# A change to a kernel

A Trainium2 kernel in raw Bass. Each change is traced through the code before it is run; then its result is given, and at the end why.

## The inputs

From the reference program:

~~~python
D_MODEL = 2048
BATCH = 1
SEQ = 256
DEPTH = 1
CHUNK = 64
RET_WIDTH = D_MODEL // 2
RET_HEADS = 8
RET_HEAD_DIM = RET_WIDTH // RET_HEADS
SSM_WIDTH = D_MODEL - RET_WIDTH
SSM_GROUP = 16
SSM_GROUPS = SSM_WIDTH // SSM_GROUP
SSM_STATE = 64
D_FF = -(-8 * D_MODEL // (3 * 256)) * 256
IN_WIDTH = 4 * RET_WIDTH + SSM_WIDTH
ROPE_BASE = 10000.0
EPS = 1e-6
kernel_name = "hybrid_retention_s5_block"
_drawn_inputs = setup_inputs
def setup_inputs(seed: int = 0) -> dict:
    key = jax.random.key(seed)
    ks = jax.random.split(key, 24)
    f32 = jnp.float32
    L = DEPTH
    def nrm(k, shape, scale):
        return jax.random.normal(k, shape, f32) * scale
    def gain(k, shape):
        return 1.0 + 0.02 * jax.random.normal(k, shape, f32)
    n = jnp.arange(SSM_STATE, dtype=f32)
    return {
        "x": nrm(ks[0], (BATCH, SEQ, D_MODEL), 1.0),
        "norm_mix_g": gain(ks[1], (L, D_MODEL)),
        "w_in": nrm(ks[2], (L, D_MODEL, IN_WIDTH), D_MODEL ** -0.5),
        "ret_gn_g": gain(ks[3], (L, RET_WIDTH)),
        "ssm_a_re": -0.5 + 0.01 * nrm(ks[4], (L, SSM_GROUPS, SSM_STATE), 1.0),
        "ssm_a_im": math.pi * n + 0.01 * nrm(ks[5], (L, SSM_GROUPS, SSM_STATE), 1.0),
        "ssm_log_dt": jax.random.uniform(ks[6], (L, SSM_GROUPS), f32, math.log(1e-3), math.log(1e-1)),
        "ssm_b_re": nrm(ks[7], (L, SSM_GROUPS, SSM_STATE, SSM_GROUP), (2 * SSM_GROUP) ** -0.5),
        "ssm_b_im": nrm(ks[8], (L, SSM_GROUPS, SSM_STATE, SSM_GROUP), (2 * SSM_GROUP) ** -0.5),
        "ssm_c_re": nrm(ks[9], (L, SSM_GROUPS, SSM_GROUP, SSM_STATE), (2 * SSM_STATE) ** -0.5),
        "ssm_c_im": nrm(ks[10], (L, SSM_GROUPS, SSM_GROUP, SSM_STATE), (2 * SSM_STATE) ** -0.5),
        "ssm_d": nrm(ks[11], (L, SSM_WIDTH), 1.0),
        "ssm_w_glu": nrm(ks[12], (L, SSM_WIDTH, SSM_WIDTH), SSM_WIDTH ** -0.5),
        "ssm_b_glu": nrm(ks[13], (L, SSM_WIDTH), 0.01),
        "ssm_out_g": gain(ks[14], (L, SSM_WIDTH)),
        "w_out": nrm(ks[15], (L, D_MODEL, D_MODEL), D_MODEL ** -0.5),
        "norm_ffn_g": gain(ks[16], (L, D_MODEL)),
        "w_gate": nrm(ks[17], (L, D_MODEL, D_FF), D_MODEL ** -0.5),
        "w_up": nrm(ks[18], (L, D_MODEL, D_FF), D_MODEL ** -0.5),
        "w_down": nrm(ks[19], (L, D_FF, D_MODEL), D_FF ** -0.5),
        "norm_final_g": gain(ks[20], (D_MODEL,)),
    }
def setup_inputs(seed=0):
    import zlib
    import numpy as np
    out = dict(_drawn_inputs(seed))
    spreads = {}
    factors = {'norm_mix_g': 2.801,
     'ret_gn_g': 54.652,
     'ssm_a_re': 200.0,
     'ssm_b_glu': 45.616,
     'ssm_out_g': 100.96,
     'norm_ffn_g': 18.974,
     'norm_final_g': 23.685,
     'ssm_a_im': 44.008,
     'ssm_log_dt': 45.848,
     'ssm_b_re': 61.48,
     'ssm_b_im': 60.192,
     'ssm_c_re': 60.696,
     'ssm_c_im': 61.384}
    for name, (base, spread) in spreads.items():
        noise = np.random.default_rng([zlib.crc32(name.encode()), seed]).standard_normal(out[name].shape)
        drawn = base * np.exp(spread * noise) if base else spread * noise
        out[name] = __import__('jax').numpy.asarray(drawn.astype(out[name].dtype))
    for name, factor in factors.items():
        out[name] = (out[name] * factor).astype(out[name].dtype)
    return out
~~~

## The kernel

This version passes the check below. Parts that the changes do not touch are left out, as marked.

~~~python
from contextlib import ExitStack
import numpy as np
import concourse.bass as bass
from concourse import mybir
P = 128
D_MODEL = 2048
SEQ = 256
TOK = SEQ // P
CHUNK = 64
HEADS = 8
HEAD_DIM = 128
RET_W = D_MODEL // 2
GROUPS, STATE, CH = 64, 64, 16
D_FF = -(-8 * D_MODEL // (3 * 256)) * 256
IN_W = 5 * RET_W
KB = D_MODEL // P
NCOL = 512
# ... lines 18 to 22 left out
RAW = 4
SPL = 4
CK = 2 * NCOL
GRP = KB // 2
# ... lines 27 to 33 left out
FFN0 = SSM0 + N_OUT
FG = D_FF // NCOL
# ... lines 36 to 42 stand in the diff
B_P2, B_P3, B_P4, B_P5, B_P1, B_P6, B_P7 = range(7)
COMBO_AT = tuple(FFN0 + 3 + 3 * c for c in range(4))
RING = 6
# ... lines 46 to 51 left out
VEC_COLS = 128
# ... lines 53 to 92 left out
GLU_ORDER = ((0, 0), (1, 0), (0, 1), (1, 1), (2, 0), (2, 1), (3, 0), (3, 1))
# ... lines 94 to 98 left out
COLS_MOVED = 3
PAIRS = [(a, b) for a in range(4) for b in range(4)]
# ... lines 101 to 108 left out
def build(nc, A, out):
# ... lines 110 to 121 left out
    def sem(name):
        return ctx.enter_context(nc.semaphore(name))
    with ctx:
# ... lines 125 to 127 left out
        actA_hi = sb("actA_hi", [P, 8, SEQ], F32R)
        actA_lo = sb("actA_lo", [P, 8, SEQ], F32R)
# ... lines 130 to 136 stand in the diff
                    [("state", [P, GROUPS, NCH], F32), ("swapped", [P, GROUPS, NCH], F32)],
                    [("below_kT", [P, GROUPS, NCH], F32), ("kT", [P, HEADS, SEQ], F32)],
                    [("warm", [P, NCOL], F32)])
        x2, state, swapped, kT, warm = (m[k] for k in ("x2", "state", "swapped", "kT", "warm"))
        m = overlay([("qT", [P, HEADS, SEQ], F32)], [("ff_turned", [P, 4, TOK, 4, 32], F32), ("ff_moved", [P, TOK, 4, 4, 32], F32)], [("u_tok", [P, TOK, 1024], F32)],
# ... lines 142 to 144 left out
        ff_turned, ff_moved = m["ff_turned"], m["ff_moved"]
# ... lines 146 to 149 left out
        s_mixed = [[m["sA_hi"][:, i] for i in range(2)], [m["sA_lo"][:, i] for i in range(2)]]
# ... lines 151 to 161 left out
        v, sg, uT, x_tok, g_final, mix_lo = (m[k] for k in ("v", "sg", "uT", "x_tok", "g_final", "mix_lo"))
        cos, sin, y1 = (cosA, m["cosB"]), (sinA, m["sinB"]), m["y1"]
        m = overlay(
# ... lines 165 to 168 left out
             ("wb1", [P, BG, LOC, CH], F32), ("wb2", [P, BG, LOC, CH], F32)],
            [("x_in", [P, X_IN], F32)],
# ... lines 171 to 179 stand in the diff
        vec = x_in[:, 0:N_VEC]
        par = x_in[:, PAR_COL:PAR_COL + 3 * GROUPS].rearrange("p (a g) -> p a g", a=3)
        wb = [m[k] for k in ("wb0", "wb1", "wb2")]
        y1T_parts = ((y1A_hi, y1A_lo), (y1B_hi, y1B_lo))
        m = overlay(
            [("b_im", [P, GROUPS, CH], F32), ("above_b_im", [P, 2, GROUPS, CH], F32), ("b_re", [P, GROUPS + 1, CH], F32),
# ... lines 186 to 194 stand in the diff
        sb("to_128", [P, 16])
# ... lines 196 to 199 left out
            [("sB_hi", [P, 2, 4, P], F32R), ("sB_lo", [P, 2, 4, P], F32R)],
# ... lines 201 to 206 stand in the diff
                    [("raw_more", [P, 2, CK], F32)])
# ... lines 208 to 226 left out
        ps = ctx.enter_context(nc.psum_tensor("ps", [P, 8, NCOL], F32))
# ... lines 228 to 230 left out
        d_raw = [sem(f"d_raw{i}") for i in range(RING)]
        d_xT = [sem(f"d_xT{i}") for i in range(KB // 2)]
        d_uTst = [sem(f"d_uTst{i}") for i in range(2)]
        d_u = [sem(f"d_u{i}") for i in range(2)]
        d_xtok = [sem(f"d_xtok{i}") for i in range(TOK)]
        d_b, d_c = sem("d_b"), sem("d_c")
        d_swap_back = [sem(f"d_swap_back{i}") for i in range(2)]
        d_dec = [sem(f"d_dec{i}") for i in range(2)]
        d_ktab = [sem(f"d_ktab{i}") for i in range(TBUF)]
        d_kst = [sem(f"d_kst{i}") for i in range(2)]
        d_rope, d_dsk, d_ident, d_xres, d_gfin, d_out = (sem(n) for n in (
            "d_rope", "d_dsk", "d_ident", "d_xres", "d_gfin", "d_out"))
        names = (
            "first_high high_done low_done pe_done xh_ready xl_ready proj_free dve_step pool_step angles_ready turn_step decays_ready scanned state_ready "
            "const_ready warm_ready table_ready c_ready ss_ready rstd_mix_ready rstd_ssm_ready rstd_ffn_ready rstd_fin_ready dt_ready trig_in_ready "
# ... lines 246 to 258 stand in the diff
        def x_cols(kb):
            first = VEC_COLS + SEQ * kb + (3 * GROUPS if kb >= 2 else 0)
            return slice(first, first + SEQ)
        def in_col(n):
            return IN_COLS[n // GRP]
        def chunk_source(n):
# ... lines 265 to 267 left out
            elif n < RET0:
                pair, half_ = GLU_ORDER[n - GLU0]
# ... lines 270 to 285 left out
        def h2_column(c, part):
            if c < 2:
                return (actA_hi, actA_lo)[part][:, 4 * c:4 * c + 4]
            return (h2B_hi, h2B_lo)[part][:, 4 * c - 8:4 * c - 4]
        def count(turn, each, n):
            return n if turn is None else turn * each + n
        def mixed_at(c):
# ... lines 293 to 301 stand in the diff
            return (actB_hi, actB_lo)[part][:, kb - 8, :]
# ... lines 303 to 310 left out
        def landed(c, turn=None):
            before = 16 * (LOOP0 // RAW) if c % RING < RAW else 0
# ... lines 313 to 330 left out
        def move(eng, pairs, turned, moved, landed):
            for a, b in pairs:
                eng.dma_start(moved[32 * b:32 * b + 32, :, a].rearrange("p t k j -> p t (k j)"),
                              turned[32 * a:32 * a + 32, b].rearrange("p t k j -> p t (k j)")).then_inc(landed, 16)
        @block.sync
        def _(sp):
# ... lines 337 to 348 left out
            def before(n):
# ... lines 350 to 389 left out
            def down(j, c):
                col, k = divmod(c - 2 * GRP, 2)
# ... lines 392 to 398 left out
            def turn(j, last=False):
                for c in range(RING, TURN + RING):
                    sp.wait_ge(S["low_done"], j * TURN + (LOOP0 + c - RING + 1))
                    if c < TURN:
                        refill(c, gate_up(j, c) if c < 2 * GRP else down(j, c))
                    elif last:
                        refill(c, down(j + 1, c - TURN + 2 * GRP))
                    else:
                        refill(c, gate_up(j + 1, c - TURN))
                    if last and c == TURN + RING - 4:
                        sp.wait_ge(S["turned"], COLS_MOVED + FG)
                        move(sp, PAIRS[0:8], ff_turned, ff_moved, d_last)
# ... lines 411 to 413 left out
            sp.wait_ge(S["mix_free"], 1 + NM * (FG - 1))
# ... lines 415 to 423 left out
        def _(act):
            def high(n):
                act.wait_ge(d_raw[n % RAW], 16 * (n // RAW + 1))
                if n >= SPL:
                    act.wait_ge(S["pe_done"], n - SPL + 1)
                if n == 0:
                    nc.scalar.activation(w_hi[:, 0, 0:NCOL], raw[:, 0, 0:NCOL], ACT.Copy).then_inc(S["first_high"], 1)
                    nc.scalar.activation(w_hi[:, 0, NCOL:], raw[:, 0, NCOL:], ACT.Copy).then_inc(S["high_done"], 1)
                    return
                nc.scalar.activation(w_hi[:, n % SPL], raw[:, n % RAW], ACT.Copy).then_inc(S["high_done"], 1)
            def loop_high(c, turn=None, at=slice(0, CK)):
                act.wait_ge(*landed(c, turn))
                act.wait_ge(S["pe_done"], count(turn, TURN, LOOP0 + c - SPL + 1))
                nc.scalar.activation(w_hi[:, c % SPL, at], raw_of(c)[:, at], ACT.Copy).then_inc(S["high_done"], 1)
            def mix_high(c, turn=None):
                q = mixed_at(c)
                for half_, step in ((slice(0, 2), 1), (slice(2, 4), 3)):
                    act.wait_ge(S["mix_step"], count(turn, 3 * NM, 3 * q + step))
                    if turn is not None and step == 1:
                        act.wait_ge(S["mix_free"], count(turn, NM, q))
                    nc.scalar.activation(mix_hi[:, q % 2, half_], mix[:, half_], ACT.Copy).then_inc(S["mix_high"], 1)
            def pair_high(c, turn=None):
                loop_high(c, turn)
                if mixed_pair(c):
                    loop_high(c + 1, turn, slice(NCOL, CK))
                    mix_high(c, turn)
                else:
# ... lines 451 to 459 stand in the diff
                    nc.scalar.activation(act_block(kb, 0), x_in[:, x_cols(kb)], ACT.Copy, scale=vec[:, V_MIX + kb:V_MIX + kb + 1]
# ... lines 461 to 463 left out
            nc.scalar.activation(half[:, 0:1], warm[:, 0:1], ACT.Copy).then_inc(S["table_ready"], 1)
            def ret_out(p):
                act.wait_ge(S["head_mm"], 2 * p + 2)
                nc.scalar.activation(ret[:, 2 * p:2 * p + 2].rearrange("p h s -> p (h s)"), ps[:, 7],
                                     ACT.Copy).then_inc(S["out_free"], 1)
# ... lines 469 to 490 left out
            def side(n):
# ... lines 492 to 511 left out
                if 0 <= evac < len(IN_COLS):
# ... lines 513 to 517 left out
                    for t in range(TOK):
                        src = ps[:, 2 * (gi % 2) + t]
                        scale = rstd[:, R_MIX, t:t + 1]
                        half_ = (c % 2) * NCOL
# ... lines 522 to 541 left out
                for b in range(NB):
# ... lines 543 to 563 left out
                    if n == V_AT[b] + 4:
# ... lines 565 to 567 left out
                        sums = ps[:, 7, 0:2 * P].rearrange("p (a s) -> p a s", a=2)
# ... lines 569 to 627 left out
            def y1T_out(r):
                h, part = divmod(r, 2)
# ... lines 630 to 637 left out
            def glu_pair(p):
                act.wait_ge(S["pe_done"], GLU0 + GLU_END[p])
# ... lines 640 to 643 left out
            def glu_half(q):
                act.wait_ge(S["zT_ready"], q + 1)
                nc.scalar.activation(sqT[:, 4 * q:4 * q + 4], zT[:, 4 * q:4 * q + 4], ACT.Square
                                     ).then_inc(S["sqT_ready"], 1)
                for c in range(4):
                    c8 = 4 * q + c
                    nc.scalar.activation(actB_hi[:, c8], zT[:, c8], ACT.Copy,
                                         scale=vec[:, V_OUTG + c8:V_OUTG + c8 + 1]).then_inc(S["ssm_hi"], 1)
# ... lines 652 to 658 left out
            def h2_high(c):
# ... lines 660 to 662 left out
                else:
                    act.wait_ge(S["h2_mm"], c + 1 - COLS_MOVED)
                for k in range(4):
                    kb = 4 * c + k
# ... lines 667 to 673 stand in the diff
                    nc.scalar.activation(sqT[:, 0:2].rearrange("p a s -> p (a s)"),
                                         x2[:, t, NCOL * c:NCOL * (c + 1)], ACT.Square,
                                         accum_out=ss4[:, 0, c, t:t + 1]).then_inc(S["x2_sq"], 1)
# ... lines 677 to 685 left out
            def silu_first():
                act.wait_ge(S["pe_done"], FFN0 + GRP)
                for t in range(TOK):
                    nc.scalar.activation(ff_act[:, t], ps[:, t], ACT.Silu, scale=rstd[:, R_FFN, t:t + 1]
                                         ).then_inc(S["silu_ready"], 1)
            def first_product(j):
                act.wait_ge(S["mix_free"], j * NM + (NM + 1))
                act.wait_ge(S["mix_low"], j * NM + NM)
                nc.scalar.activation(mix[:, 0], ps[:, B_P1], ACT.Copy).then_inc(S["p1_ready"], 1)
            def silu(j):
                act.wait_ge(S["turned"], j + (COLS_MOVED + 1))
                act.wait_ge(S["sum_step"], j * 4 + 4)
# ... lines 698 to 703 stand in the diff
                                     ).then_inc(S["ffT_hi_ready"], 1)
            act.wait_ge(S["rstd_ffn_ready"], 1)
            silu_first()
            for n in range(FFN0 + GRP + 4, LOOP0):
                high(n)
                for c in range(4):
                    if n == COMBO_AT[c] + 2:
# ... lines 711 to 723 stand in the diff
                        silu(j)
                    if c == GRP + SPL + 3:
                        ffT_high(j + 1)
                    if last and c == 2 * GRP + 9:
                        act.wait_ge(d_last, MOVED // 2)
# ... lines 729 to 735 stand in the diff
                loop_high(TURN + c, FG - 2)
            for i, (t, at) in enumerate(LAST_ORDER):
                act.wait_ge(S["last_added"], i + 1)
# ... lines 739 to 752 left out
        def _(dve):
# ... lines 754 to 763 left out
            def loop_low(c, turn=None, at=slice(0, CK)):
                dve.wait_ge(S["high_done"], count(turn, TURN, LOOP0 + c + 1))
                tt(w_lo[:, c % SPL, at], raw_of(c)[:, at], w_hi[:, c % SPL, at].bitcast(F32), ALU.subtract
                   ).then_inc(S["low_done"], 1)
# ... lines 768 to 964 left out
            def y1_low(q):
                dve.wait_ge(S["y1T_hi_ready"], q + 1)
                hi, lo = y1T_parts[q]
                tt(lo[:], y1T[:, 4 * q:4 * q + 4], hi[:].bitcast(F32), ALU.subtract).then_inc(S["y1T_lo_ready"], 1)
            def glu_half(q):
                dve.wait_ge(S["sig_ready"], 4 * q + 4)
                at = slice(4 * q, 4 * q + 4)
                tt(zT[:, at], zT[:, at], y1T[:, at], ALU.mult).then_inc(S["zT_ready"], 1)
                dve.wait_ge(S["ssm_hi"], 4 * q + 4)
                dve.wait_ge(S["zT_ready"], q + 1)
                for c in range(4 * q, 4 * q + 4):
                    gain_low(actB_lo[:, c], zT[:, c], V_OUTG + c, actB_hi[:, c]).then_inc(S["ssm_lo"], 1)
# ... lines 977 to 982 left out
            def h2_low(c):
                for k in range(4):
                    kb = 4 * c + k
                    if k % 2 == 0:
                        dve.wait_ge(S["h2_hi"], kb + 2)
                    gain_low(col_block(h2(kb, 1), c), turned_col(c, k), V_FFN + kb, col_block(h2(kb, 0), c)
                             ).then_inc(S["h2_lo"], 1)
            def out_col_ret(c):
                if c == 0:
                    dve.wait_ge(d_xres, 16)
# ... lines 993 to 1008 stand in the diff
                for t in range(TOK):
                    last = stt(ff_act[:, t], ps[:, 4 + t], rstd[:, R_FFN, t:t + 1], ff_act[:, t], ALU.mult, ALU.mult)
                last.then_inc(S["ff_ready"], 1)
            def ff(count):
                dve.wait_ge(S["silu_ready"], count * 2)
                for t in range(TOK):
                    last = stt(ff_act[:, t], mix[:, 2 * t + 1], rstd[:, R_FFN, t:t + 1], ff_act[:, t], ALU.mult, ALU.mult)
                last.then_inc(S["ff_ready"], 1)
            def h_column(c):
# ... lines 1018 to 1042 stand in the diff
                dve.wait_ge(*landed(c + 1, turn))
                if c % TURN // 2 != MIXED[0]:
                    dve.wait_ge(S["mix_low"], count(turn, NM, q))
                elif turn is not None:
                    dve.wait_ge(S["ff_ready"], turn + 2)
                blocks = raw_pairs[c // 2 % (RING // 2)].rearrange("p s (b n) -> p (s b) n", b=2)
                b11, b21, b12 = (blocks[:, i] for i in range(3))
                tt(mix[:, 0:2], b12.unsqueeze(1).to_broadcast([P, 2, NCOL]), blocks[:, 0::3], ALU.subtract
                   ).then_inc(S["mix_step"], 1)
                dve.wait_ge(S["mix_step"], count(turn, 3 * NM, 3 * q + 1))
                tt(mix[:, 2], b11, mix[:, 1], ALU.subtract).then_inc(S["mix_step"], 1)
                dve.wait_ge(S["mix_step"], count(turn, 3 * NM, 3 * q + 2))
                tt(mix[:, 3], b21, mix[:, 2], ALU.subtract).then_inc(S["mix_step"], 1)
            def mix_low(c, turn=None):
                q = mixed_at(c)
                dve.wait_ge(S["mix_high"], count(turn, 2 * NM, 2 * q + 2))
                tt(mix_lo[:, q % 2], mix[:], mix_hi[:, q % 2].bitcast(F32), ALU.subtract).then_inc(S["mix_low"], 1)
            def first_sums(j):
                dve.wait_ge(S["p1_ready"], j + 1)
                tt(mix[:, 1], ps[:, B_P6], mix[:, 0], ALU.add).then_inc(S["sum_step"], 1)
                dve.wait_ge(S["sum_step"], j * 4 + 1)
                tt(mix[:, 2], ps[:, B_P7], mix[:, 1], ALU.add).then_inc(S["sum_step"], 1)
            def last_sums(j):
                dve.wait_ge(S["pe_done"], j * TURN + (LOOP0 + 2 * GRP))
                dve.wait_ge(S["sum_step"], j * 4 + 2)
                tt(mix[:, 1::2], mix[:, 1:3], ps[:, B_P5].unsqueeze(1).to_broadcast([P, 2, NCOL]), ALU.add
                   ).then_inc(S["sum_step"], 1)
                dve.wait_ge(S["sum_step"], j * 4 + 3)
                tt(mix[:, 0:3], ps[:, B_P2:B_P4 + 1], mix[:, 0:3], ALU.add).then_inc(S["sum_step"], 1)
            def turn_blocks(count, moved):
                dve.wait_ge(S["ff_ready"], count)
                if moved is not None:
                    dve.wait_ge(d_moved, moved)
                else:
                    dve.wait_ge(d_cols[2], MOVED // 2)
# ... lines 1078 to 1084 stand in the diff
                    dve.wait_ge(d_cols[c - 2], MOVED // 2)
                    dve.wait_ge(d_cols_pool[c - 2], MOVED // 2)
                turned_blocks(col_turned[c % 2], x2[:, :, NCOL * c:NCOL * (c + 1)])
            def turned_blocks(to, x):
                for t in range(TOK):
                    last = nc.vector.transpose(to[:, :, t].rearrange("p b k j -> p k b j"),
                                               x[:, t].rearrange("p (k b j) -> p k b j", k=4, b=4))
                last.then_inc(S["turned"], 1)
            def ffT_low(count):
# ... lines 1094 to 1105 stand in the diff
                if n == 6:
                    angles()
# ... lines 1108 to 1149 left out
                if n == RET0 + SQUARES_AT:
                    dve.wait_ge(S["sqT_ready"], 2)
                    for k in (4, 2):
                        if k < 4:
                            dve.wait_ge(S["sq_added"], 1)
                        tt(sqT[:, 0:k], sqT[:, 0:k], sqT[:, k:2 * k], ALU.add).then_inc(S["sq_added"], 1)
                if n == RET0 + SQUARES_AT + 5:
                    dve.wait_ge(S["ssq_mm"], 1)
                    ts(ss[:, R_SSM], ps[:, 4, 0:TOK], 1 / RET_W, EPS, ALU.mult, ALU.add).then_inc(S["ssq_ready"], 1)
# ... lines 1159 to 1184 left out
            def pair_low(c, turn=None):
                loop_low(c, turn)
                if mixed_pair(c):
                    loop_low(c + 1, turn, slice(NCOL, CK))
                    mix_low(c, turn)
                else:
                    loop_low(c + 1, turn)
            pair_low(0)
            mix_sums(2)
# ... lines 1194 to 1201 stand in the diff
                        mix_sums(c, j)
                    pair_low(c, j)
                d = 2 * GRP
                loop_low(d, j)
                ffT_low(j + 1)
                loop_low(d + 1, j)
                first_sums(j)
                last_sums(j)
# ... lines 1210 to 1242 stand in the diff
            turn(FG - 2, last=True)
# ... lines 1244 to 1250 stand in the diff
            def gain_col(col):
                at = slice(NCOL * col, NCOL * (col + 1))
                dve.wait_ge(S["last_added"], 2 * col + 2)
                tt(x_gain[:, :, at], x2[:, :, at], g_final[:, at].unsqueeze(1).to_broadcast([P, TOK, NCOL]),
                   ALU.mult).then_inc(S["gain_done"], 1)
            def add_part(i):
# ... lines 1257 to 1263 stand in the diff
                t, at = LAST_ORDER[i]
                dve.wait_ge(S["last_added"], i + 1)
                tt(x_gain[:, t, at], x2[:, t, at], g_final[:, at], ALU.mult).then_inc(S["gain_done"], 1)
# ... lines 1267 to 1297 left out
        def _(pool):
# ... lines 1299 to 1374 left out
            pool.wait_ge(S["ssq_ready"], 1)
            rsqrt(rstd[:, R_SSM], ss[:, R_SSM], S["rstd_ssm_ready"])
            for c in range(COLS_MOVED):
                pool.wait_ge(S["turned"], c + 1)
                if c == 2:
                    pool.wait_ge(S["h2_lo"], 4)
                move(pool, PAIRS[8:], col_turned[c % 2], col_moved[c % 2], d_cols_pool[c])
            for c in range(1, 4):
                pool.wait_ge(S["x2_sq"], 2 * c + 2)
                link(tt(ss4[:, 0, 0], ss4[:, 0, 0], ss4[:, 0, c], ALU.add))
            link(ts(ss[:, R_FFN], ss4[:, 0, 0], 1 / D_MODEL, EPS, ALU.mult, ALU.add))
            rsqrt(rstd[:, R_FFN], ss[:, R_FFN], S["rstd_ffn_ready"])
# ... lines 1387 to 1392 stand in the diff
            pool.wait_ge(d_last_pool, MOVED // 2)
            nc.gpsimd.drain()
            pool.wait_ge(S["fin_sq"], 4)
            mean = ss[:, R_FIN]
            link(tt(mean, ss4[:, 1, 0], ss4[:, 1, 1], ALU.add))
            link(ts(mean, mean, 1.0, EPS, ALU.mult, ALU.add))
            for t in range(TOK):
                one = slice(t, t + 1)
# ... lines 1401 to 1411 left out
        def _(pe):
# ... lines 1413 to 1417 left out
            def column_chunk(n, s, blocks, banks, first, last, frees=None):
                parts = [(k, t, slice(NCOL * k, NCOL * (k + 1)), slice(P * t, P * (t + 1))) for k in range(2) for t in range(TOK)]
# ... lines 1420 to 1426 left out
                ins.then_inc(S["pe_done"], 1)
            def chunk_by_kinds(n, blocks, banks, first, last):
                s = n % SPL
                parts = [(k, t, slice(NCOL * k, NCOL * (k + 1)), slice(P * t, P * (t + 1))) for k in range(2) for t in range(TOK)]
# ... lines 1431 to 1461 left out
            def plain_unit(u, s, fresh, done):
                (a11, a12), (a21, a22) = tokens(u, 0), tokens(u, 1)
                s3, s5 = ([s_plain[part][PLAIN.index(u)][:, i] for part in range(2)] for i in range(2))
                hi, lo = w_blocks(w_hi, s), w_blocks(w_lo, s)
# ... lines 1466 to 1471 left out
            def mixed_unit(u, s, q, turn, fresh, done):
# ... lines 1473 to 1479 left out
                hi, lo = ([x[:, q % 2, b] for b in range(4)] for x in (mix_hi, mix_lo))
# ... lines 1481 to 1587 left out
            def y_batch(b):
# ... lines 1589 to 1596 left out
                for a in range(2):
                    first = y_half(b).start + P * a
# ... lines 1599 to 1607 left out
            def y1_transposes(r):
                h, part = divmod(r, 2)
# ... lines 1610 to 1631 left out
            def channel_squares():
                pe.wait_ge(S["const_ready"], 1)
                pe.wait_ge(S["sq_added"], 2)
                pe.wait_ge(S["ret_lo"], 4)
                for t in range(TOK):
                    for k in range(2):
# ... lines 1638 to 1644 stand in the diff
                        at = (k % 2) * SEQ + t * P
                        col = P * (4 * c + k)
                        ins = tr(ps[:, 4 + 2 * (c % 2) + k // 2, at:at + P], x2[:, t, col:col + P], ident[:])
                ins.then_inc(S["h2_mm"], 1)
            def ff_transposes(count, bank=4):
                pe.wait_ge(S["ff_ready"], count)
# ... lines 1651 to 1699 left out
            for n in range(GLU0, RET0):
                pair, half_ = GLU_ORDER[n - GLU0]
                if half_ == 0:
                    if pair < 2:
                        pe.wait_ge(S["proj_free"], 18 + 2 * pair)
                    else:
                        pe.wait_ge(S["sig_ready"], 2 * (pair - 1))
                pe.wait_ge(S["y1T_lo_ready"], 1 + half_)
                ready(n)
                for k in range(4):
                    hi, lo = (x[:, k] for x in y1T_parts[half_])
                    for j in range(2):
                        at = slice(SEQ * k + P * j, SEQ * k + P * (j + 1))
                        o = ps[:, 2 * (pair % 2) + j, 0:SEQ]
                        first, last = half_ == 0 and k == 0, half_ == 1 and k == 3
                        mm(o, w_hi[:, n % SPL, at], hi, start=first, stop=False)
                        mm(o, w_hi[:, n % SPL, at], lo, start=False, stop=False)
                        ins = mm(o, w_lo[:, n % SPL, at], hi, start=False, stop=last)
                ins.then_inc(S["pe_done"], 1)
                side(n)
            for n in range(RET0, FFN0):
# ... lines 1721 to 1727 stand in the diff
                    pe.wait_ge(S["ret_lo"], 2 * i + 2)
                if part == 1 and c == 0 and i == 0:
                    pe.wait_ge(S["ssm_lo"], 8)
                ready(n)
                column_chunk(n, n % SPL, act_pair(8 * part + 2 * i), 2 * (c % 2), i == 0, i == 3)
                side(n)
# ... lines 1734 to 1742 stand in the diff
                column_chunk(n, n % SPL, h2_pair(2 * i), 4 * up, i == 0, i == GRP - 1,
                             frees="mix_free" if n == LOOP0 - 1 else None)
                side(n)
            def turn(j):
                shared, own = {B_P2, B_P3, B_P4, B_P5}, {B_P1, B_P6, B_P7}
                for u in range(GRP):
                    c = 2 * u
                    fresh = (shared if u == 0 else set()) | (own if u == MIXED[0] else set())
                    done = (shared if u == GRP - 1 else set()) | (own if u == MIXED[-1] else set())
                    if u == 0:
# ... lines 1753 to 1759 stand in the diff
                    else:
                        plain_unit(u, (LOOP0 + c) % SPL, fresh, done)
                for c in range(2 * GRP, TURN):
                    col, k = divmod(c - 2 * GRP, 2)
                    if c == 2 * GRP:
                        pe.wait_ge(S["ffT_lo_ready"], j + 1)
# ... lines 1766 to 1772 stand in the diff
            turn(FG - 2)
# ... lines 1774 to 1780 stand in the diff
                column_chunk(None, i % SPL, ff_pair(ffE_hi, ffE_lo, 2 * k), 6 - 2 * (col % 2), k == 0, k == 1)
            for i, (t, cols) in enumerate(LAST_ORDER[4:]):
                tok = slice(P * t, P * (t + 1))
                col, start = divmod(cols.start, NCOL)
                width = cols.stop - cols.start
                if i == 0:
                    pe.wait_ge(S["last_added"], 2)
# ... lines 1788 to 1818 left out
def kernel(**inputs):
# ... lines 1820 to 1827 left out
    def cols(name):
# ... lines 1829 to 1861 left out
~~~

## The check

Each version is built for the chip and then run in the instruction-level simulator with its race detector on. The run must end, and the outputs must be finite and agree with the reference within bounds. A version can fail by a data race, a semaphore race, a deadlock, NaN or inf, wrong values, a read of memory that it has not written, or a refusal by the build. The simulator fills memory that was never written with NaN and refuses most reads of bytes that still belong to an earlier tile. The race detector takes semaphore waits and drains, with what follows from them, as order. Queue order serves between TensorE's matmuls and transposes, except in the row-tile case below; on another engine it does not order a compute instruction's write after an earlier compute instruction's read, whatever the distance. It also counts as data races, when nothing orders them, two engines on one PSUM bank and 32-partition quadrant, reads included; two matmuls from different row tiles of one tiling mode into one bank and quadrant; and two Pool instructions in which different Q7 cores both read or both write the same 16 partitions, the cores being counted from each operand's start partition. A wait on an engine's compute instruction covers its earlier compute instructions. Most reads of SBUF or PSUM bytes last written under another tensor's name are refused, padding included.

## Change 1, to the kernel above

~~~diff
--- before.py
+++ after.py
@@ -36,7 +36,7 @@
 LOOP0 = FFN0 + 2 * GRP
 TURN = 3 * GRP
 TAIL0 = LOOP0 + TURN * (FG - 1)
-UNITS = "CSCSSCSC"
+UNITS = "CSSSCSSC"
 MIXED = tuple(u for u in range(GRP) if UNITS[u] == "S")
 PLAIN = tuple(u for u in range(GRP) if UNITS[u] == "C")
 NM = len(MIXED)
@@ -130,7 +130,9 @@
         m = overlay(
             [("actB_hi", [P, 8, SEQ], F32R), ("actB_lo", [P, 8, SEQ], F32R)],
             [("ffT_hi", [P, 4, SEQ], F32R), ("ffT_lo", [P, 4, SEQ], F32R), ("ff_act", [P, TOK, NCOL], F32), ("h_sum", [P, 4, SEQ], F32)],
+            [("below_col_a", [P, 3 * 1024], F32), ("col_a", [P, TOK, NCOL], F32)],
         )
+        col_a = m["col_a"]
         actB_hi, actB_lo, ffT_hi, ffT_lo, ff_act, h_sum = (
             m[k] for k in ("actB_hi", "actB_lo", "ffT_hi", "ffT_lo", "ff_act", "h_sum"))
         m = overlay([("x2", [P, TOK, D_MODEL], F32)],
@@ -171,9 +173,10 @@
             [("below_y1B_hi_room", [P, VEC_COLS], F32), ("y1B_hi", [P, 4, SEQ], F32R), ("y1B_lo", [P, 4, SEQ], F32R), ("between", [P, 8, SEQ], F32),
              ("y1A_hi", [P, 4, SEQ], F32R), ("y1A_lo", [P, 4, SEQ], F32R)],
             [("below_h2B_hi_room", [P, VEC_COLS], F32), ("h2B_hi", [P, 8, SEQ], F32R), ("h2B_lo", [P, 8, SEQ], F32R),
-             ("sC_hi", [P, 4, 2, P], F32R), ("sC_lo", [P, 4, 2, P], F32R)],
+             ("sC_hi", [P, 3, 2, P], F32R), ("sC_lo", [P, 3, 2, P], F32R), ("sD_hi", [P, 4, P], F32R), ("sD_lo", [P, 4, P], F32R)],
         )
-        s_plain = [[m["sC_hi"][:, i] for i in range(4)], [m["sC_lo"][:, i] for i in range(4)]]
+        s_last = m["sD_hi"], m["sD_lo"]
+        s_plain = [[m[name][:, i] for i in range(len(PLAIN))] for name in ("sC_hi", "sC_lo")]
         y1A_hi, y1A_lo, y1B_hi, y1B_lo, cl, k_tab, decays, wb_t, x_in, h2B_hi, h2B_lo = (
             m[k] for k in ("y1A_hi", "y1A_lo", "y1B_hi", "y1B_lo", "cl", "k_tab", "decays", "wb_t", "x_in",
                            "h2B_hi", "h2B_lo"))
@@ -186,9 +189,11 @@
              ("c", [P, 2, GROUPS, CH], F32), ("pr", [P, LOC + 1, GROUPS], F32), ("pi", [P, LOC + 1, GROUPS], F32)],
             [("qs", [P, TOK, NCOL], F32), ("qr", [P, TOK, NCOL], F32), ("rot", [P, TOK, NCOL], F32)],
             [("zT", [P, 8, SEQ], F32), ("sqT", [P, 8, SEQ], F32), ("y1T", [P, 8, SEQ], F32)],
-            [("mix_hi", [P, 2, 4, NCOL], F32R), ("mix", [P, 4, NCOL], F32), ("s_sum", [P, 6, P], F32)],
+            [("mix_hi", [P, 2, 4, NCOL], F32R), ("mix", [P, 4, NCOL], F32), ("s_sum", [P, 8, P], F32)],
+            [("below_col_b", [P, 3 * 2048], F32), ("col_b", [P, TOK, NCOL], F32)],
             [("x_gain", [P, TOK, D_MODEL], F32)],
         )
+        col_out = (col_a, m["col_b"])
         mix_hi, mix, s_sum = (m[k] for k in ("mix_hi", "mix", "s_sum"))
         b_im, b_re, c_tab, pr, pi = (m[k] for k in ("b_im", "b_re", "c", "pr", "pi"))
         qs, qr, rot, zT, sqT, y1T, x_gain = (m[k] for k in ("qs", "qr", "rot", "zT", "sqT", "y1T", "x_gain"))
@@ -201,6 +206,8 @@
         )
         for part, x in enumerate((m["sB_hi"], m["sB_lo"])):
             s_mixed[part] += [x[:, i] for i in range(2)]
+        for part in range(2):
+            s_mixed[part].append(s_last[part][:])
         wbT, dec, sT = (m[k] for k in ("wbT", "dec", "sT"))
         cl_slots = [cl[:, i] for i in range(CBUF)] + [m["cl_extra"][:]]
         m = overlay([("cl_t", [P, BG, LOC + 1, CH], F32), ("kst", [P, 2, 2, KPAD * CH], F32)],
@@ -246,13 +253,14 @@
             "trig_ready pow_ready uT_mm u_copied cl_ready wb_ready wb0_ready wb_mm k_mm wbT_ready "
             "kpsum_free kst_ready r8_ready b_pad_ready v_mm v_free qr_ready qk_mm qk_free score_mm sT_ready head_mm out_free "
             "bn_ready rret_ready ret_ready retT_mm ret_hi ret_lo y_mm y1_ready zero_ready vt_ready vT_mm y1T_mm y1T_ready y1T_hi_ready y1T_lo_ready sig_ready "
-            "zT_ready sqT_ready ssm_hi ssm_lo sq_added ssq_mm ssq_ready cols_added last_added h2_mm h2_hi h2_lo x2_sq silu_ready ff_ready "
+            "zT_ready sqT_ready ssm_hi ssm_lo sq_added ssq_mm ssq_ready col_done last_added h2_mm h2_hi h2_lo x2_sq silu_ready ff_ready "
             "turned ffT_mm ffT_hi_ready ffT_lo_ready fin_sq gain_done fin_ready fin1_ready last_mm "
             "h_summed s_summed s_hi s_lo mix_step mix_high mix_low mix_free p1_ready sum_step"
         ).split()
         d_moved = sem("d_moved")
         d_cols = [sem(f"d_cols{i}") for i in range(COLS_MOVED)]
         d_cols_pool = [sem(f"d_cols_pool{i}") for i in range(COLS_MOVED)]
+        d_added = [sem(f"d_added{i}") for i in range(2)]
         d_last, d_last_pool = sem("d_last"), sem("d_last_pool")
         S = {n: sem(n) for n in names}
         block = ctx.enter_context(nc.Block())
@@ -293,9 +301,14 @@
             return NM * (c // TURN) + MIXED.index(c % TURN // 2)
         def mixed_pair(c):
             return c % TURN < 2 * GRP and c % TURN // 2 in MIXED
-        def column_combos(c):
-            one = 2 * c if 2 * c in MIXED else 2 * c + 1
-            return MIXED.index(one), PLAIN.index(4 * c + 1 - one), one - 2 * c
+        def combo_parts(c):
+            first, parts = 0, []
+            for u in (2 * c, 2 * c + 1):
+                width = 4 if u in MIXED else 2
+                to = [s_mixed[part][MIXED.index(u)] if u in MIXED else s_plain[part][PLAIN.index(u)] for part in range(2)]
+                parts.append((s_sum[:, first:first + width], to))
+                first += width
+            return parts
         def act_block(kb, part):
             if kb < 8:
                 return (actA_hi, actA_lo)[part][:, kb, :]
@@ -451,9 +464,8 @@
                     loop_high(c + 1, turn)
             def combo_high(c):
                 act.wait_ge(S["s_summed"], c + 1)
-                i, k, _ = column_combos(c)
-                nc.scalar.activation(s_mixed[0][i], s_sum[:, 0:4], ACT.Copy).then_inc(S["s_hi"], 1)
-                nc.scalar.activation(s_plain[0][k], s_sum[:, 4:6], ACT.Copy).then_inc(S["s_hi"], 1)
+                for sums, (hi, _) in combo_parts(c):
+                    nc.scalar.activation(hi, sums, ACT.Copy).then_inc(S["s_hi"], 1)
             def xh(r):
                 act.wait_ge(d_xT[r], 16)
                 for kb in (2 * r, 2 * r + 1):
@@ -667,7 +679,7 @@
                     nc.scalar.activation(col_block(h2(kb, 0), c), turned_col(c, k), ACT.Copy, scale=vec[:, V_FFN + kb:V_FFN + kb + 1]
                                          ).then_inc(S["h2_hi"], 1)
             def x2_square(c):
-                act.wait_ge(S["cols_added"], 5 + c)
+                act.wait_ge(S["col_done"], 5 + c)
                 for t in range(TOK):
                     if c or t:
                         act.wait_ge(S["x2_sq"], 2 * c + t)
@@ -698,6 +710,12 @@
                 for t in range(TOK):
                     nc.scalar.activation(ff_act[:, t], mix[:, 2 * t], ACT.Silu, scale=rstd[:, R_FFN, t:t + 1]
                                          ).then_inc(S["silu_ready"], 1)
+            def column_out(j, col, first=False):
+                act.wait_ge(S["pe_done"], j * TURN + (LOOP0 + 2 * GRP + 2 * col + 2))
+                if not (first and col < 2):
+                    act.wait_ge(d_added[col % 2], j * 32 + 16 * (col // 2))
+                b0 = 6 - 2 * (col % 2)
+                nc.scalar.activation(col_out[col % 2][:], ps[:, b0:b0 + 2], ACT.Copy).then_inc(S["col_done"], 1)
             def ffT_high(count):
                 act.wait_ge(d_moved, count * MOVED)
                 nc.scalar.activation(turned_view(ffT_hi[:]), moved_view, ACT.Copy
@@ -711,13 +729,17 @@
                         combo_high(c)
             for c in (0, 2):
                 pair_high(c)
-            def turn(j, last=False):
+            def turn(j, first=False, last=False):
                 for c in range(SPL, TURN + SPL):
+                    if c == TURN + 2:
+                        column_out(j, 3, first)
                     if c < 2 * GRP or c >= TURN and not last:
                         if c % 2 == 0:
                             pair_high(c, j)
                     else:
                         loop_high(c, j)
+                    if c in (2 * GRP + 5, 2 * GRP + 7, TURN + 1):
+                        column_out(j, (c - 2 * GRP - 5) // 2, first)
                     if c == 2 * GRP + 1:
                         first_product(j)
                     if c == 2 * GRP + 3:
@@ -729,7 +751,8 @@
                         act.wait_ge(d_last_pool, MOVED // 2)
                         nc.scalar.activation(turned_view(ffE_hi[:]), moved_view, ACT.Copy
                                              ).then_inc(S["ffT_hi_ready"], 1)
-            with act.Fori(0, FG - 2) as j:
+            turn(0, first=True)
+            with act.Fori(1, FG - 2) as j:
                 turn(j)
             turn(FG - 2, last=True)
             for c in range(SPL, GRP):
@@ -993,16 +1016,16 @@
                 dve.wait_ge(S["pe_done"], RET0 + 4 * (c + 1))
                 cols = x2[:, :, NCOL * c:NCOL * (c + 1)]
                 b0 = 2 * (c % 2)
-                tt(cols, ps[:, b0:b0 + 2], cols, ALU.add).then_inc(S["cols_added"], 1)
+                tt(cols, ps[:, b0:b0 + 2], cols, ALU.add).then_inc(S["col_done"], 1)
             def out_col_ssm(c):
                 if c == 0:
                     dve.wait_ge(S["rstd_ssm_ready"], 1)
                 dve.wait_ge(S["pe_done"], SSM0 + 4 * (c + 1))
-                dve.wait_ge(S["cols_added"], c + 1)
+                dve.wait_ge(S["col_done"], c + 1)
                 for t in range(TOK):
                     cols = x2[:, t, NCOL * c:NCOL * (c + 1)]
                     last = stt(cols, ps[:, 2 * (c % 2) + t], rstd[:, R_SSM, t:t + 1], cols, ALU.mult, ALU.add)
-                last.then_inc(S["cols_added"], 1)
+                last.then_inc(S["col_done"], 1)
             def ff_first():
                 dve.wait_ge(S["pe_done"], LOOP0)
                 dve.wait_ge(S["silu_ready"], 2)
@@ -1018,25 +1041,31 @@
                 tt(h_sum[:], h2_column(c, 0).bitcast(F32), h2_column(c, 1).bitcast(F32), ALU.add
                    ).then_inc(S["h_summed"], 1)
             def combos(c):
-                _, _, one = column_combos(c)
                 pair = h_sum[:].rearrange("p (u k) (t s) -> p u k t s", u=2, t=TOK)
-                (a11, a21), (a12, a22) = ([pair[:, one, k, t] for t in range(TOK)] for k in range(2))
-                plain = pair[:, 1 - one]
-                dve.wait_ge(S["h_summed"], 3 * c + 1)
+                done = sum(1 + 2 * (u in MIXED) for u in range(2 * c)) - c
+                dve.wait_ge(S["h_summed"], done + 1)
                 if c:
                     dve.wait_ge(S["s_lo"], 2 * c)
-                tt(s_sum[:, 0], a21, a22, ALU.add).then_inc(S["h_summed"], 1)
-                tt(s_sum[:, 2], a21, a11, ALU.subtract)
-                tt(s_sum[:, 4:6], plain[:, :, 0], plain[:, :, 1], ALU.subtract)
-                dve.wait_ge(S["h_summed"], 3 * c + 2)
-                tt(s_sum[:, 1], s_sum[:, 0], a11, ALU.subtract).then_inc(S["h_summed"], 1)
-                dve.wait_ge(S["h_summed"], 3 * c + 3)
-                tt(s_sum[:, 3], a12, s_sum[:, 1], ALU.subtract).then_inc(S["s_summed"], 1)
+                mixed = []
+                for i, (sums, _) in enumerate(combo_parts(c)):
+                    if 2 * c + i in MIXED:
+                        a11, a21, a12, a22 = (pair[:, i, k, t] for k in range(2) for t in range(TOK))
+                        tt(sums[:, 0], a21, a22, ALU.add).then_inc(S["h_summed"], 1)
+                        tt(sums[:, 2], a21, a11, ALU.subtract)
+                        mixed.append((sums, a11, a12))
+                    else:
+                        last = tt(sums, pair[:, i, :, 0], pair[:, i, :, 1], ALU.subtract)
+                for i, (sums, a11, _) in enumerate(mixed):
+                    dve.wait_ge(S["h_summed"], done + 2 + i)
+                    tt(sums[:, 1], sums[:, 0], a11, ALU.subtract).then_inc(S["h_summed"], 1)
+                for i, (sums, _, a12) in enumerate(mixed):
+                    dve.wait_ge(S["h_summed"], done + 2 + len(mixed) + i)
+                    last = tt(sums[:, 3], a12, sums[:, 1], ALU.subtract)
+                last.then_inc(S["s_summed"], 1)
             def combo_low(c):
-                i, k, _ = column_combos(c)
                 dve.wait_ge(S["s_hi"], 2 * c + 2)
-                tt(s_mixed[1][i], s_sum[:, 0:4], s_mixed[0][i].bitcast(F32), ALU.subtract).then_inc(S["s_lo"], 1)
-                tt(s_plain[1][k], s_sum[:, 4:6], s_plain[0][k].bitcast(F32), ALU.subtract).then_inc(S["s_lo"], 1)
+                for sums, (hi, lo) in combo_parts(c):
+                    tt(lo, sums, hi.bitcast(F32), ALU.subtract).then_inc(S["s_lo"], 1)
             def mix_sums(c, turn=None):
                 q = mixed_at(c)
                 dve.wait_ge(*landed(c, turn))
@@ -1078,7 +1107,7 @@
                     dve.wait_ge(d_cols_pool[2], MOVED // 2)
                 turned_blocks(ff_turned, ff_act)
             def turn_column(c):
-                dve.wait_ge(S["cols_added"], 5 + c)
+                dve.wait_ge(S["col_done"], 5 + c)
                 if c == 0:
                     dve.wait_ge(S["ret_lo"], 8)
                 if c >= 2:
@@ -1094,12 +1123,6 @@
                 dve.wait_ge(S["ffT_hi_ready"], count)
                 tt(turned_view(ffT_lo[:]), moved_view,
                    turned_view(ffT_hi[:]).bitcast(F32), ALU.subtract).then_inc(S["ffT_lo_ready"], 1)
-            def down_col(chunks, before, c):
-                dve.wait_ge(S["pe_done"], chunks)
-                dve.wait_ge(S["cols_added"], before)
-                b0 = 6 - 2 * (c % 2)
-                cols = x2[:, :, NCOL * c:NCOL * (c + 1)]
-                tt(cols, ps[:, b0:b0 + 2], cols, ALU.add).then_inc(S["cols_added"], 1)
             def side(n):
                 if n == 3:
                     modulus()
@@ -1194,8 +1217,6 @@
             ff_first()
             pair_low(2)
             turn_blocks(1, None)
-            def down_add(j, col):
-                down_col(j * TURN + (LOOP0 + 2 * GRP + 2 * col + 2), j * 4 + (col + 5), col)
             def turn(j, last=False):
                 for c in range(SPL, 2 * GRP, 2):
                     if mixed_pair(c):
@@ -1210,33 +1231,25 @@
                 loop_low(d + 2, j)
                 loop_low(d + 3, j)
                 ff(j + 2)
+                loop_low(d + 4, j)
                 if last:
-                    loop_low(d + 4, j)
                     turn_blocks(FG, (FG - 1) * MOVED)
-                    down_add(j, 0)
                 else:
-                    down_add(j, 0)
-                    loop_low(d + 4, j)
                     turn_blocks(j + 2, (j + 1) * MOVED)
                 loop_low(d + 5, j)
                 loop_low(d + 6, j)
                 loop_low(d + 7, j)
-                down_add(j, 1)
                 if last:
                     loop_low(TURN, j)
                     loop_low(TURN + 1, j)
-                    down_add(j, 2)
                     dve.wait_ge(S["ffT_hi_ready"], FG)
                     tt(turned_view(ffE_lo[:]), moved_view, turned_view(ffE_hi[:]).bitcast(F32), ALU.subtract
                        ).then_inc(S["ffT_lo_ready"], 1)
                     loop_low(TURN + 2, j)
                     loop_low(TURN + 3, j)
-                    down_add(j, 3)
                 else:
                     pair_low(TURN, j)
-                    down_add(j, 2)
                     mix_sums(TURN + 2, j)
-                    down_add(j, 3)
                     pair_low(TURN + 2, j)
             with dve.Fori(0, FG - 2) as j:
                 turn(j)
@@ -1244,7 +1257,7 @@
             def add_col(col):
                 at = slice(NCOL * col, NCOL * (col + 1))
                 dve.wait_ge(S["pe_done"], TAIL0 + 2 * col + 2)
-                dve.wait_ge(S["cols_added"], 4 * (FG - 1) + col + 5)
+                dve.wait_ge(d_added[col % 2], 32 * (FG - 1) - 16 * (1 - col // 2))
                 for t in range(TOK):
                     tt(x2[:, t, at], ps[:, 6 - 2 * (col % 2) + t], x2[:, t, at], ALU.add
                        ).then_inc(S["last_added"], 1)
@@ -1257,7 +1270,8 @@
                 t, at = LAST_ORDER[i]
                 dve.wait_ge(S["last_mm"], i - 3)
                 if i == 4:
-                    dve.wait_ge(S["cols_added"], 4 * FG + 4)
+                    dve.wait_ge(d_added[0], 32 * (FG - 1))
+                    dve.wait_ge(d_added[1], 32 * (FG - 1))
                 tt(x2[:, t, at], ps[:, LAST_BANK[i - 4], 0:at.stop - at.start], x2[:, t, at], ALU.add
                    ).then_inc(S["last_added"], 1)
             def gain_part(i):
@@ -1387,6 +1401,10 @@
             for j in range(FG - 1):
                 pool.wait_ge(S["turned"], j + (COLS_MOVED + 1))
                 move(pool, PAIRS, ff_turned, ff_moved, d_moved)
+                for col in range(4):
+                    pool.wait_ge(S["col_done"], 4 * j + 9 + col)
+                    pool.dma_start(x2[:, :, NCOL * col:NCOL * (col + 1)], col_out[col % 2][:], accum_op=ALU.add
+                                   ).then_inc(d_added[col % 2], 16)
             pool.wait_ge(S["turned"], COLS_MOVED + FG)
             pool.wait_ge(S["ffT_lo_ready"], FG - 1)
             move(pool, PAIRS[8:], ff_turned, ff_moved, d_last_pool)
@@ -1638,7 +1656,7 @@
                         ins = mm(ps[:, 4, t:t + 1], sqT[:, k, P * t:P * (t + 1)], ones[:], start=(k == 0), stop=(k == 1))
                 ins.then_inc(S["ssq_mm"], 1)
             def h2_transposes(c):
-                pe.wait_ge(S["cols_added"], 5 + c)
+                pe.wait_ge(S["col_done"], 5 + c)
                 pe.wait_ge(S["ssq_ready"], 1)
                 for k in range(4):
                     for t in range(TOK):
@@ -1721,7 +1739,7 @@
                 idx, i = divmod(n - RET0, 4)
                 c, part = idx % 4, idx // 4
                 if i == 0 and idx >= 2:
-                    pe.wait_ge(S["cols_added"], idx - 1)
+                    pe.wait_ge(S["col_done"], idx - 1)
                 if part == 0 and i == 0 and c < 2:
                     pe.wait_ge(S["sig_ready"], 6 + 2 * c)
                 if part == 0 and c == 0:
@@ -1734,9 +1752,9 @@
             for n in range(FFN0, LOOP0):
                 up, i = divmod(n - FFN0, GRP)
                 if n == FFN0:
-                    pe.wait_ge(S["cols_added"], 7)
+                    pe.wait_ge(S["col_done"], 7)
                 if n == FFN0 + GRP:
-                    pe.wait_ge(S["cols_added"], 8)
+                    pe.wait_ge(S["col_done"], 8)
                 if not up and i % 2 == 0:
                     pe.wait_ge(S["h2_lo"], 2 * i + 4)
                 ready(n)
@@ -1753,7 +1771,7 @@
                         pe.wait_ge(S["silu_ready"], (j + 1) * 2)
                     if u == MIXED[0]:
                         pe.wait_ge(S["ff_ready"], j + 1)
-                        pe.wait_ge(S["cols_added"], j * 4 + 8)
+                        pe.wait_ge(S["col_done"], j * 4 + 8)
                     ready(LOOP0 + c + 1, turn=j)
                     if u in MIXED:
                         mixed_unit(u, (LOOP0 + c) % SPL, mixed_at(c), j, fresh, done)
@@ -1766,7 +1784,7 @@
                         pe.wait_ge(S["sum_step"], j * 4 + 2)
                     ready(LOOP0 + c, turn=j)
                     if k == 0 and col >= 2:
-                        pe.wait_ge(S["cols_added"], j * 4 + (7 + col))
+                        pe.wait_ge(S["col_done"], j * 4 + (7 + col))
                     column_chunk(None, c % SPL, ff_pair(ffT_hi, ffT_lo, 2 * k), 6 - 2 * (col % 2), k == 0, k == 1)
             with pe.Fori(0, FG - 2) as j:
                 turn(j)
@@ -1774,7 +1792,7 @@
             for i in range(GRP // 2):
                 col, k = divmod(i, 2)
                 if k == 0:
-                    pe.wait_ge(S["cols_added"], 4 * (FG - 1) + 7 + col)
+                    pe.wait_ge(S["col_done"], 4 * (FG - 1) + 7 + col)
                 if i == 0:
                     pe.wait_ge(S["ffT_lo_ready"], FG)
                 ready(TAIL0 + i)
~~~

### Trace

1. Hunks in order.
- `UNITS` becomes "CSSSCSSC".
- `col_a` is overlaid over `h_sum`.
- `sC` shrinks to 3 and `sD` is added.
- `s_sum` goes from 6 to 8 and `col_b` is overlaid.
- `s_mixed` gains a fifth entry.
- `cols_added` becomes `col_done`, and `d_added` is new.
- `combo_parts` replaces `column_combos`, and `combo_high` follows it.
- ACT gains `column_out` (banks 4..7 to `col_out`), and its turn 0 is unrolled.
- DVE: `combos` and `combo_low` are rewritten, and `down_col`/`down_add` are removed. The tail waits move to `d_added`.
- Pool gains four accumulating DMAs per turn into `x2`.
- PE waits are renamed.

2. Constants. KB = 16, GRP = 8, TURN = 24, SPL = 4. D_FF = 22*256 = 5632, so FG = 11 and turns run j = 0..9. MIXED = (1,2,3,5,6), PLAIN = (0,4,7), NM = 5.

3. Overlays. `col_a` begins at float 3072. `ffT_hi`, `ffT_lo` and `ff_act` take 3*1024, so it covers exactly `h_sum`. `col_b` begins at 6144. `mix_hi` (4096) and `mix` (2048) end there, so it covers exactly `s_sum` (8*128 = 1024). Are those two dead by then? ACT has run every `combo_high` before turn 0, and `s_summed` 4 follows the last read of `h_sum`. The last readers of `s_sum` are the `combo_low` ops; DVE issues them ahead of `loop_low` ops whose `low_done` must precede the chunks behind the awaited `pe_done`. The `sC`/`sD` member is 128 + 4096 + 1536 + 1024 = 6784 floats against 6272 for the `y1` member. Growth is at most 2 KiB there, and the total cannot be formed.

4. `combos` counts. For c = 0, `done` = 0, and the increments are 1 (`h_column`) + 2. For c = 1, `done` = (1+3)-1 = 3. Units 2 and 3 are both mixed and add 1+4, giving 8. For c = 2, `done` = (1+3+3+3)-2 = 8. That agrees. `s_sum` width for c = 1 is 4+4 = 8, which fits. The index order of a11, a21, a12, a22 matches k outer, t inner. `s_hi` and `s_lo` still rise by 2 per c.

5. `col_done`. DVE gives 8 (four ret columns, four ssm columns). ACT then gives one per column, so `column_out(j, col)` brings it to 4j+col+9, which is what the pool waits for. PE waits for 4j+9 before column 2 reuses banks 6,7 and for 4j+8 before the own banks. Both agree.

6. Accumulating DMAs: can two meet on `d_added` or on the same bytes of `x2`? `column_out(j, 2)` waits for `d_added[0]` at 32j+16, so column 0's DMA has landed before column 2's is issued. `column_out(j, 0)` waits for 32j, so the previous turn's columns 0 and 2 have landed. The chain d_added, ACT, `col_done`, pool orders same-byte accumulates. It keeps one DMA per semaphore in flight, as the Trainium skill's DMA page asks. Accumulation from GpSimd is legal there as SWDGE. The first accumulate comes after `x2_sq`, the transposes and DVE's column turns, because `pe_done` and `turned` stand before it.

7. ACT placement in an ordinary turn. `column_out(j,0)` at c = 21 wants `pe_done` LOOP0+18, the same value `loop_high(21)` already awaited. At c = 23, 20 is wanted and met. At c = 25, 22 is wanted, which `pair_high(24)` already needed. At c = 26, before `pair_high(26)`, 24 is wanted. PE needs chunk 23 split, which ACT issued at c = 23 and DVE handles with `loop_low(d + 7)`. The column-3 chunks wait for `col_done` 4j+10, given at c = 23. No cycle arises for j < 9.

8. Mixed slots with NM = 5. Turn j's ACT and DVE at c = TURN+2 = 26 use `mixed_at(26)` = 5+0 = 5, so `mix_hi[:, q % 2]` writes slot 1. In the next turn PE calls `mixed_unit` with `mixed_at(2)` = 0 and reads `x[:, q % 2, b]`, slot 0. Slot 0 holds q = 4 of the previous turn. With NM = 4, 4 % 2 = 0 matched. Do the waits turn this into a race? ACT's q = 2 into slot 0 waits for `mix_free` 5(j+1)+2, which includes PE's unit q = 0, so accesses stay ordered. The data are simply another unit's weight sums for turns 1..9. That is a wrong-value fault visible at the end of a run.

9. The last turn, j = 9, `last=True`. On ACT, c runs 4..27. At c = 25 (TURN+1) `column_out(9, 2)` is issued and `col_done` reaches 4*9+9+2 = 47. In the same iteration `if last and c == 2 * GRP + 9` is also c = 25, since 16+9 = 25. It executes `act.wait_ge(d_last, MOVED // 2)` and then `act.wait_ge(d_last_pool, MOVED // 2)`. `column_out(9, 3)` is issued only at `if c == TURN + 2`, c = 26, behind that wait.

10. Who raises `d_last_pool`? It is only `move(pool, PAIRS[8:], ff_turned, ff_moved, d_last_pool)`, which stands after the pool's `for j in range(FG - 1)` loop. That loop's j = 9 trip ends with col = 3: `pool.wait_ge(S["col_done"], 4 * j + 9 + col)`, which is 48.

11. Can anything else bring `col_done` from 47 to 48? DVE gives 4+4 before the loop and its `down_add` increments are removed. ACT gives 4 for each of turns 0..8 (36, total 44), then three in turn 9 (47). The 48th is `column_out(9, 3)` itself. The pool's queue is blocked at its wait, so its later `move` is not reached. ACT's queue is blocked at `d_last_pool`, so `column_out(9, 3)` is not reached. The cycle is closed on every schedule. Before the change the pool went straight from its move to the final one, so the wait at c = 25 was reachable.

12. Tail waits. `add_col(0)` wants `d_added[0]` at 320-16 = 304, which is column 0 of turn 9. The final waits want 320 on each. The counts fit, but the second half of the tail depends on column 3's DMA, which never goes out.

13. Ranking. The cycle of steps 9 to 11 is certain and stops the run before any output is compared. The slot parity of step 8 would give wrong values only if the run ended. No unordered access was found in turns 0..9 ahead of the stop. The forecast is a deadlock in the last turn between ACT on `d_last_pool` and the pool on `col_done` 48.

Verdict before the run: it deadlocks (chance of passing: 2 in 100).

### Result

The version deadlocked.

~~~text
DeadlockException: Deadlock detected!
simulate(): machine quiescent with 9 timeline(s) still parked — deadlock:
  Core 0: ACT waits for PL, PL waits for ACT.
  The program has branches, so an instruction said to be still to come may never run.
  Core 0: ACT is stuck at I-1901 (Activation, kernel.py:752): d_last_pool (Sem146) is 0 and must be >= 128. PL I-3686 (DMACopy, kernel.py:346) would add 16, but comes 2 instructions after I-3683, where PL is stuck; 7 more instructions would add to it.
  Core 0: PL is stuck at I-3683 (DMACopy, kernel.py:1406): col_done (Sem218) is 47 and must be >= 48. ACT I-1904 (Activation, kernel.py:718) would add 1, but comes 2 instructions after I-1901, where ACT is stuck.
  Core 0: DVE is stuck at I-3181 (TensorTensor, kernel.py:1246): ffT_hi_ready (Sem228) is 10 and must be >= 11. ACT I-1901 (Activation, kernel.py:752) would add 1, but ACT is stuck at it.
  Core 0: PE is stuck at I-7038 (EventSemaphore, just before kernel.py:1441): ffT_lo_ready (Sem229) is 10 and must be >= 11. DVE I-3181 (TensorTensor, kernel.py:1246) would add 1, but DVE is stuck at it.
  Core 0: SP is stuck at I-639 (DMACopy, kernel.py:434): fin_ready (Sem232) is 0 and must be >= 1. DVE I-3221 (TensorScalarPtr, kernel.py:1286) would add 1, but comes 23 instructions after I-3181, where DVE is stuck; 4 more instructions would add 
~~~

## Trying a fix

Steps 9 to 11 found it: ACT's `d_last_pool` (0, needs 128) and PL's `col_done` (47, needs 48) form the cycle; the SP line is cut. With the pool's order kept, `column_out(9, 3)` must precede that wait. Step 8's slot mismatch is mended at both writers, whose `q` reaches 5.

~~~diff
--- before.py
+++ after.py
@@ -455,5 +455,5 @@
                     if turn is not None and step == 1:
                         act.wait_ge(S["mix_free"], count(turn, NM, q))
-                    nc.scalar.activation(mix_hi[:, q % 2, half_], mix[:, half_], ACT.Copy).then_inc(S["mix_high"], 1)
+                    nc.scalar.activation(mix_hi[:, q % NM % 2, half_], mix[:, half_], ACT.Copy).then_inc(S["mix_high"], 1)
             def pair_high(c, turn=None):
                 loop_high(c, turn)
@@ -747,5 +747,5 @@
                     if c == GRP + SPL + 3:
                         ffT_high(j + 1)
-                    if last and c == 2 * GRP + 9:
+                    if last and c == 2 * GRP + 10:
                         act.wait_ge(d_last, MOVED // 2)
                         act.wait_ge(d_last_pool, MOVED // 2)
@@ -1086,5 +1086,5 @@
                 q = mixed_at(c)
                 dve.wait_ge(S["mix_high"], count(turn, 2 * NM, 2 * q + 2))
-                tt(mix_lo[:, q % 2], mix[:], mix_hi[:, q % 2].bitcast(F32), ALU.subtract).then_inc(S["mix_low"], 1)
+                tt(mix_lo[:, q % NM % 2], mix[:], mix_hi[:, q % NM % 2].bitcast(F32), ALU.subtract).then_inc(S["mix_low"], 1)
             def first_sums(j):
                 dve.wait_ge(S["p1_ready"], j + 1)
~~~

At c = 26 `column_out(9, 3)` comes first and gives `col_done` 48, so the pool reaches its last move; `loop_high(26)` needs nothing from DVE's `ffE_lo`. Slot 0 is now rewritten for the next turn after unit 4 read it: `first_product` already waited for `mix_free` 5j + 6. The main risk is an order in the left-out tail or mixed-unit lines that the stop hid; it weighs less than the closed cycle. Chance of passing: 82 in 100.

The patched version passed the check.

The run confirms that the closed cycle is gone and that the outputs agree; the patched version was not run on a chip. The patch cures both faults and keeps the whole change. ACT's last waits and `ffE_hi` come one trip later, after `loop_high(26)`. By the code, issuing `column_out(9, 3)` at c = 25, ahead of the waits, would also serve; this was not run. The slot hunks were not tested alone, and that each mixed unit raises `mix_free` rests on left-out lines.

## Why change 1 failed

The deciding rule comes from the code: two in-order queues stop when each waits for an increment that lies behind the other's wait. Before the change the pool had no `col_done` waits, so its last move was always reachable. A chip would hang too (not run); the Trainium skill's page on debugging hangs names unsatisfiable semaphore waits as a usual cause.

A slot carried across turns must have the same index at its writer and its reader; the even NM = 4 gave that.

The trace in hindsight. The forecast was right: steps 9 to 11 decided it. Step 3 places the `combo_low` calls on left-out lines, and its room total could not be formed; the build went through.

Step 8's second fault is real by the code, but the first run stopped before any output was compared, so its wrong values were never seen in a run. The patched version indexes both writers with `q % NM % 2`, and ACT's earlier wait in `first_product` keeps the rewrite of slot 0 behind the previous turn's last mixed unit. That unit has `q` = 4 and u = 6; the "unit 4" of the fix text is its `q`.

To carry over. When work that waits on one engine is added to another queue's loop, check in every trip, a special last one included, that no increment the new waits need stands behind a wait of that engine for something queued after the new waits. When a unit count turns odd, recheck every modulo-2 slot that carries across the turn.
